# A change to a kernel

A Trainium2 kernel in Tile. Each change is traced through the code before it is run; then its result is given, and at the end why.

## The reference

~~~python
import jax, jax.numpy as jnp
from jax import lax
import numpy as np
D_MODEL = 1024
BATCH = 1
SEQ = 2048
DEPTH = 2
HEAD_DIM = 64
N_HEADS_A = D_MODEL // HEAD_DIM
WIDTH_A = N_HEADS_A * HEAD_DIM
N_Q_HEADS_B = D_MODEL // HEAD_DIM
N_KV_HEADS_B = 4
GROUP_B = N_Q_HEADS_B // N_KV_HEADS_B
WIDTH_B = N_Q_HEADS_B * HEAD_DIM
KV_WIDTH_B = N_KV_HEADS_B * HEAD_DIM
WINDOW = 128
Q_BLOCK = 128
ROT_DIM = HEAD_DIM // 4
ROPE_THETA = 500000.0
EPS = 1e-6
N_A_LAYERS = DEPTH // 2
N_B_LAYERS = DEPTH - N_A_LAYERS
kernel_name = "yoco_fox_swa_sink_hybrid"
def rmsnorm(x, g):
    xf = x.astype(jnp.float32)
    y = xf * lax.rsqrt(jnp.mean(xf * xf, axis=-1, keepdims=True) + EPS)
    return (y * g.astype(jnp.float32)).astype(x.dtype)
def partial_rope(x, positions):
    x_rot, x_pass = x[..., :ROT_DIM], x[..., ROT_DIM:]
    half = ROT_DIM // 2
    inv_freq = jnp.power(jnp.float32(ROPE_THETA), -jnp.arange(0, ROT_DIM, 2, dtype=jnp.float32) / ROT_DIM)
    ang = positions.astype(jnp.float32)[:, None] * inv_freq[None, :]
    cos = jnp.cos(ang)[None, :, None, :]
    sin = jnp.sin(ang)[None, :, None, :]
    xr = x_rot.astype(jnp.float32)
    x1, x2 = xr[..., :half], xr[..., half:]
    rot = jnp.concatenate([x1 * cos - x2 * sin, x1 * sin + x2 * cos], axis=-1)
    return jnp.concatenate([rot.astype(x.dtype), x_pass], axis=-1)
def fox_attention(q, k, v, log_f):
    b, s, h, d = q.shape
    nb = s // Q_BLOCK
    scale = HEAD_DIM ** -0.5
    c = jnp.cumsum(log_f, axis=1)
    c_k = jnp.transpose(c, (0, 2, 1))
    q_blocks = jnp.moveaxis(q.reshape(b, nb, Q_BLOCK, h, d), 1, 0)
    c_blocks = jnp.moveaxis(c_k.reshape(b, h, nb, Q_BLOCK), 2, 0)
    k_pos = jnp.arange(s)
    def block(args):
        idx, qi, ci = args
        logits = jnp.einsum('bqhd,bkhd->bhqk', qi, k, preferred_element_type=jnp.float32) * scale
        logits = logits + ci[..., :, None] - c_k[..., None, :]
        q_pos = idx * Q_BLOCK + jnp.arange(Q_BLOCK)
        causal = k_pos[None, :] <= q_pos[:, None]
        logits = jnp.where(causal, logits, -jnp.inf)
        p = jax.nn.softmax(logits, axis=-1)
        return jnp.einsum('bhqk,bkhd->bqhd', p.astype(v.dtype), v)
    out = lax.map(block, (jnp.arange(nb), q_blocks, c_blocks))
    return jnp.moveaxis(out, 0, 1).reshape(b, s, h, d)
def swa_sink_attention(q, k, v, sinks):
    b, s, hq, d = q.shape
    hkv = k.shape[2]
    g = hq // hkv
    nb = s // WINDOW
    scale = HEAD_DIM ** -0.5
    qb = q.reshape(b, nb, WINDOW, hkv, g, d)
    pad = ((0, 0), (WINDOW, 0), (0, 0), (0, 0))
    kb = jnp.pad(k, pad).reshape(b, nb + 1, WINDOW, hkv, d)
    vb = jnp.pad(v, pad).reshape(b, nb + 1, WINDOW, hkv, d)
    k_band = jnp.concatenate([kb[:, :-1], kb[:, 1:]], axis=2)
    v_band = jnp.concatenate([vb[:, :-1], vb[:, 1:]], axis=2)
    logits = jnp.einsum('bnqhgd,bnkhd->bnhgqk', qb, k_band, preferred_element_type=jnp.float32) * scale
    diff = (jnp.arange(WINDOW)[:, None] + WINDOW) - jnp.arange(2 * WINDOW)[None, :]
    in_window = (diff >= 0) & (diff < WINDOW)
    k_abs = jnp.arange(nb)[:, None] * WINDOW + jnp.arange(2 * WINDOW)[None, :] - WINDOW
    valid = in_window[None] & (k_abs >= 0)[:, None, :]
    logits = jnp.where(valid[None, :, None, None], logits, -jnp.inf)
    sink = jnp.broadcast_to(sinks.astype(jnp.float32).reshape(1, 1, hkv, g, 1, 1), logits.shape[:-1] + (1,))
    probs = jax.nn.softmax(jnp.concatenate([logits, sink], axis=-1), axis=-1)[..., :-1]
    out = jnp.einsum('bnhgqk,bnkhd->bnqhgd', probs.astype(v.dtype), v_band)
    return out.reshape(b, s, hq, d)
def setup_inputs(seed: int = 0) -> dict:
    key = jax.random.key(seed)
    ks = jax.random.split(key, 20)
    f32 = jnp.float32
    in_a = 3 * WIDTH_A + N_HEADS_A + WIDTH_A
    in_b = WIDTH_B + WIDTH_B
    return {
        "x": jax.random.normal(ks[0], (BATCH, SEQ, D_MODEL), f32),
        "positions": jnp.arange(SEQ, dtype=jnp.int32),
        "norm_a_g": 1.0 + 0.02 * jax.random.normal(ks[1], (N_A_LAYERS, D_MODEL), f32),
        "w_in_a": jax.random.normal(ks[2], (N_A_LAYERS, D_MODEL, in_a), f32) * D_MODEL ** -0.5,
        "b_forget": 3.0 + 0.1 * jax.random.normal(ks[3], (N_A_LAYERS, N_HEADS_A), f32),
        "qnorm_a_g": 1.0 + 0.02 * jax.random.normal(ks[4], (N_A_LAYERS, HEAD_DIM), f32),
        "knorm_a_g": 1.0 + 0.02 * jax.random.normal(ks[5], (N_A_LAYERS, HEAD_DIM), f32),
        "w_out_a": jax.random.normal(ks[6], (N_A_LAYERS, WIDTH_A, D_MODEL), f32) * WIDTH_A ** -0.5,
        "kv_norm_g": 1.0 + 0.02 * jax.random.normal(ks[7], (D_MODEL,), f32),
        "w_kv": jax.random.normal(ks[8], (D_MODEL, 2 * KV_WIDTH_B), f32) * D_MODEL ** -0.5,
        "knorm_b_g": 1.0 + 0.02 * jax.random.normal(ks[9], (HEAD_DIM,), f32),
        "norm_b_g": 1.0 + 0.02 * jax.random.normal(ks[10], (N_B_LAYERS, D_MODEL), f32),
        "w_in_b": jax.random.normal(ks[11], (N_B_LAYERS, D_MODEL, in_b), f32) * D_MODEL ** -0.5,
        "qnorm_b_g": 1.0 + 0.02 * jax.random.normal(ks[12], (N_B_LAYERS, HEAD_DIM), f32),
        "sinks": 0.5 * jax.random.normal(ks[13], (N_B_LAYERS, N_Q_HEADS_B), f32),
        "w_out_b": jax.random.normal(ks[14], (N_B_LAYERS, WIDTH_B, D_MODEL), f32) * WIDTH_B ** -0.5,
    }
def reference(x, positions, norm_a_g, w_in_a, b_forget, qnorm_a_g, knorm_a_g, w_out_a,
              kv_norm_g, w_kv, knorm_b_g, norm_b_g, w_in_b, qnorm_b_g, sinks, w_out_b):
    b, s, _ = x.shape
    h = x
    k_shared = None
    v_shared = None
    for layer in range(DEPTH):
        if layer < N_A_LAYERS:
            i = layer
            u = rmsnorm(h, norm_a_g[i])
            proj = u @ w_in_a[i]
            q, k, v, f_logit, gate = jnp.split(
                proj, [WIDTH_A, 2 * WIDTH_A, 3 * WIDTH_A, 3 * WIDTH_A + N_HEADS_A], axis=-1)
            q = rmsnorm(q.reshape(b, s, N_HEADS_A, HEAD_DIM), qnorm_a_g[i])
            k = rmsnorm(k.reshape(b, s, N_HEADS_A, HEAD_DIM), knorm_a_g[i])
            v = v.reshape(b, s, N_HEADS_A, HEAD_DIM)
            log_f = jax.nn.log_sigmoid((f_logit + b_forget[i]).astype(jnp.float32))
            o = fox_attention(q, k, v, log_f).reshape(b, s, WIDTH_A)
            h = h + (o * jax.nn.silu(gate)) @ w_out_a[i]
        else:
            if layer == N_A_LAYERS:
                u_kv = rmsnorm(h, kv_norm_g)
                k_s, v_s = jnp.split(u_kv @ w_kv, [KV_WIDTH_B], axis=-1)
                k_shared = partial_rope(rmsnorm(k_s.reshape(b, s, N_KV_HEADS_B, HEAD_DIM), knorm_b_g), positions)
                v_shared = v_s.reshape(b, s, N_KV_HEADS_B, HEAD_DIM)
            j = layer - N_A_LAYERS
            u = rmsnorm(h, norm_b_g[j])
            q, gate = jnp.split(u @ w_in_b[j], [WIDTH_B], axis=-1)
            q = partial_rope(rmsnorm(q.reshape(b, s, N_Q_HEADS_B, HEAD_DIM), qnorm_b_g[j]), positions)
            o = swa_sink_attention(q, k_shared, v_shared, sinks[j]).reshape(b, s, WIDTH_B)
            h = h + (o * jax.nn.silu(gate)) @ w_out_b[j]
    return h
_drawn_inputs = setup_inputs
def setup_inputs(seed=0):
    import zlib
    import numpy as np
    out = dict(_drawn_inputs(seed))
    spreads = {}
    factors = {'norm_a_g': 8.0,
     'b_forget': 4.541,
     'qnorm_a_g': 8.0,
     'knorm_a_g': 8.0,
     'kv_norm_g': 8.0,
     'knorm_b_g': 8.0,
     'norm_b_g': 8.0,
     'qnorm_b_g': 8.0,
     'sinks': 200.0}
    for name, (base, spread) in spreads.items():
        noise = np.random.default_rng([zlib.crc32(name.encode()), seed]).standard_normal(out[name].shape)
        drawn = base * np.exp(spread * noise) if base else spread * noise
        out[name] = __import__('jax').numpy.asarray(drawn.astype(out[name].dtype))
    for name, factor in factors.items():
        out[name] = (out[name] * factor).astype(out[name].dtype)
    return out
~~~

## The kernel

This version passes the check below. Parts that the changes do not touch are left out, as marked.

~~~python
import math
from contextlib import ExitStack
from functools import partial
from itertools import cycle
import numpy as np
import concourse.bass as bass
import concourse.tile as tile
from concourse import mybir
from concourse._compat import with_exitstack
F32 = mybir.dt.float32
F32R = mybir.dt.float32r
BF16 = mybir.dt.bfloat16
I16 = mybir.dt.int16
I32 = mybir.dt.int32
AF = mybir.ActivationFunctionType
ALU = mybir.AluOpType
AX = mybir.AxisListType
PSUM = bass.MemoryType.PSUM
DRAM = bass.MemoryType.DRAM
P = 128
S = 2048
D = 1024
NTB = S // P
NDT = D // P
H = 16
HD = 64
NKV = 4
G = H // NKV
CH = 512
NCH = S // CH
EPS = 1e-6
NEG = -1e30
ROT = 16
THETA = 500000.0
V_LAG = 3
AHEAD = 13
SUM_LAG = 5
LOAD_AT = 7
PREP_AT = (284, 298)
RAW_AT = 302
KEPT = 2 * 3 * NDT
PAIRS_LOADED = 5
PAIRS_READY = 2
KV_LOAD_AT = 1
KV_SPLIT_AT = 3
NORM_AHEAD = 2
LOADED_AHEAD = 3
QK_LAG = 1
FACTOR_AT = 7
ROW_AT = 2
JOBS_AT = (0, 3, 6, 9)
MAX_AT = 5
EARLY = 24
REST_AT = 3
VECTORS_AT = 8
ANGLES_AT = 11
FORGET_AT = (1, 5, 8, 9, 10, 11)
T_LAG_B = 3
V_LAG_B = 4
O_LAG_B = 8
B_AHEAD = 8
B_LOAD_AT = 6
B_SPLIT_AT = 4
FEED_1 = 0
FEED_2 = 6
SLOTS = dict(big=8, st=4, wr=2, wh=9, wl=9, sq=2, qn=2, rows=1, rot=1, ro1=1, ro2=2)
BANKS = dict(b2=3, pa=1, pb=1)
BANKS_B = dict(b2=2, fl=1, pa=2, pb=1)
BANKS_ATT = dict(sc=3, mx=1, pa=1, pb=1, ac=1)
def r_(ap):
    return ap.bitcast(F32R)
def f_(ap):
    return ap.bitcast(F32)
class Pairs:
    def __init__(self, trunk, w):
        self.t, self.w = trunk, w
        self.tiles, self.raws, self.W, self.Y = {}, {}, {}, {}
        self.loaded = self.ready = 0
    def load(self, s, tags=("wh", "wl", "wh", "wl")):
        self.tiles[s] = [self.t.sb(tag, [P, CH]) for tag in tags]
        self.t.gated_load(s // NDT, s % NDT, self.tiles[s])
        self.loaded = s + 1
    def prepare(self, s):
        if s % 4 == 0:
            self.Y[s // 4] = self.t.sb("big", [P, 4, 2, CH], F32R)
        self.t.gated(self.y(s), self.tiles.pop(s))
        self.ready = s + 1
    def y(self, s):
        return self.Y[s // 4][:, s % 4]
    def weight_load(self, p, to=None):
        self.raws[p] = self.t.sb("st", [P, D]) if to is None else to
        self.t.nc.sync.dma_start(out=self.raws[p], in_=self.w[p * P : (p + 1) * P, :])
    def weight_split(self, p):
        nc = self.t.nc
        if p % 2 == 0:
            both = self.t.sb("big", [P, 2, 2, D], F32R)
            self.W[p], self.W[p + 1] = both[:, 0], both[:, 1]
        h, lo = (self.W[p][:, k] for k in range(2))
        raw = self.raws.pop(p)
        nc.scalar.copy(h, raw)
        nc.vector.tensor_tensor(lo, raw, f_(h), ALU.subtract)
    def step(self, s):
        while self.loaded < min(s + PAIRS_LOADED + 1, NCH * NDT):
            self.load(self.loaded)
        if self.ready < min(s + PAIRS_READY + 1, NCH * NDT):
            self.prepare(self.ready)
        if s + PAIRS_READY < NDT:
            self.weight_split(s + PAIRS_READY)
        if s + NDT // 2 < NDT:
            self.weight_load(s + NDT // 2)
class Trunk:
    def __init__(self, ctx, tc, a, out):
        self.ctx, self.tc, self.nc, self.a, self.out = ctx, tc, tc.nc, a, out
        dr = ctx.enter_context(tc.tile_pool(name="dram", bufs=1, space=DRAM))
        self.d = {
            name: dr.tile(shape, F32, name=name, tag=name)
# ... lines 117 to 135 left out
        self.const = ctx.enter_context(tc.tile_pool(name="const", bufs=1))
        self.mem = ctx.enter_context(tc.tile_pool(name="mem", bufs=1))
# ... lines 138 to 140 left out
    def sb(self, tag, shape, dt=F32, bufs=None):
        return self.mem.tile(shape, dt, name=tag, tag=tag, bufs=bufs or SLOTS[tag])
    def psum(self, banks):
        if self.acc_open is not None:
            self.acc_open.__exit__(None, None, None)
            self.acc_open = None
        if banks is not None:
            self.banks = banks
            self.acc_open = self.tc.tile_pool(
                name="acc", bufs=1, space=PSUM, reuse_waits="tile"
            )
            self.acc = self.acc_open.__enter__()
    def ps(self, tag, shape):
        return self.acc.tile(shape, F32, name=tag, tag=tag, bufs=self.banks[tag])
    def constants(self):
        nc, cp, a = self.nc, self.const, self.a
        def select(view, src, pattern, base, cm, fill):
            nc.gpsimd.affine_select(
                out=view, in_=src, pattern=pattern, compare_op=ALU.is_ge,
                fill=fill, base=base, channel_multiplier=cm,
            )
        def tile_(name, shape, dt=F32):
            return cp.tile(shape, dt, name=name, tag=name)
        self.ones = tile_("ones", [P, P])
        nc.gpsimd.memset(self.ones, 1.0)
        self.tri = tile_("tri", [P, P])
        select(self.tri, self.ones, [[1, P]], 0, -1, 0.0)
        self.ident = tile_("ident", [P, P])
        select(self.ident, self.tri, [[-1, P]], 0, 1, 0.0)
        self.fold = tile_("fold", [P, 32])
        nc.vector.tensor_tensor(self.fold, self.ident[:, :32], self.ident[:, 32:64], ALU.add)
        for c in (64, 96):
            nc.vector.tensor_tensor(self.fold, self.fold, self.ident[:, c : c + 32], ALU.add)
        nc.vector.tensor_single_scalar(self.fold, self.fold, 2.0, ALU.mult)
        self.identb = tile_("identb", [P, P], BF16)
        nc.vector.tensor_copy(self.identb, self.ident)
        self.mask_s = tile_("mask_s", [P, 2, P], BF16)
        nc.gpsimd.memset(self.mask_s, 0.0)
        for i in range(2):
            select(self.mask_s[:, i], self.mask_s[:, i], [[1, P]], 0, -1, NEG)
        self.band = tile_("band", [P, 2, P], BF16)
        nc.gpsimd.memset(self.band[:, 0], 0.0)
        select(self.band[:, 0, :], self.band[:, 0, :], [[-1, P]], 0, 1, NEG)
        nc.vector.tensor_tensor(self.band[:, 1], self.tri, self.ident, ALU.subtract)
        self.loads = []
        warm = tile_("warm", [P, 1])
        nc.scalar.activation(warm, self.ones[:, :1], AF.Sqrt)
        def vector(name, n, views):
            t = tile_(name, [P, n])
            for rows, src in views:
                self.loads.append((t[rows], src))
            return t
        def column(name, src, n):
            return vector(name, n, [(slice(0, P), src.rearrange("(t p) -> p t", p=P))])
        def pair_column(name, src):
            col = src.rearrange("(p o) -> p o", o=1)
            return vector(name, 1, [(slice(0, HD), col), (slice(HD, P), col)])
        def row(name, src, n):
            return vector(name, n, [(slice(0, P), src.to_broadcast([P, n]))])
        self.g_a = column("g_a", a["norm_a_g"][0], NDT)
        self.bf = row("bf", a["b_forget"], H)
# ... lines 202 to 209 left out
    def load_vectors(self, loads):
        for t, src in loads:
            self.tc.keep_in_program_order(
                self.nc.sync.dma_start(out=t, in_=src, allow_slow_non_contiguous=True)
            )
    def vectors(self):
        nc = self.nc
        self.load_vectors(self.loads[1:])
        for t in (self.g_qb, self.g_kb):
            for s in range(2):
                nc.vector.memset(t[s * HD : s * HD + ROT, :], 1.0)
        nc.vector.tensor_single_scalar(self.g_qb, self.g_qb, HD**-0.5, ALU.mult)
    def angles(self):
        nc, a = self.nc, self.a
        sh = [P, NTB, 8]
        pi = self.sb("sq", [P, NTB], I32)
        self.tc.keep_in_program_order(
# ... lines 227 to 231 left out
        pf = self.sb("qn", [P, NTB])
# ... lines 233 to 249 left out
        cst = self.const.tile([P, 2, NTB, 8], F32, name="cossin", tag="cossin")
        cs, sn = cst[:, 0], cst[:, 1]
# ... lines 252 to 257 left out
        self.cs, self.sn = cs, sn
    def rotary(self, g):
        nc = self.nc
        t = self.sb("rot", [P, 2, NTB, ROT])
        C, T = t[:, 0], t[:, 1]
        def gb(lo):
            return g[:, lo : lo + 8].unsqueeze(1).to_broadcast([P, NTB, 8])
        nc.vector.tensor_tensor(C[:, :, :8], self.cs, gb(0), ALU.mult)
        nc.vector.tensor_tensor(C[:, :, 8:], self.cs, gb(8), ALU.mult)
        nc.vector.scalar_tensor_tensor(T[:, :, :8], self.sn, -1.0, gb(8), ALU.mult, ALU.mult)
        nc.vector.tensor_tensor(T[:, :, 8:], self.sn, gb(0), ALU.mult)
        return C, T
    def flip(self, out, in_):
        return self.nc.tensor.transpose(out, in_, self.ident)
    def rstd(self, sm, n, count, ss=None, out=None):
        nc = self.nc
        ss_, v, r, t = (sm[:, i, :n] for i in range(4))
        ss = ss_ if ss is None else ss
        nc.vector.tensor_scalar(v, ss, 1.0 / count, EPS, ALU.mult, ALU.add)
        nc.scalar.activation(t, v, AF.Sqrt)
        nc.vector.reciprocal(r, t)
        nc.vector.tensor_tensor(t, r, r, ALU.mult)
        nc.vector.scalar_tensor_tensor(t, t, -0.5, v, ALU.mult, ALU.mult)
        out = r if out is None else out
        nc.vector.scalar_tensor_tensor(out, t, 1.5, r, ALU.add, ALU.mult)
        return out
    def load_block(self, src, tb):
        xt = self.sb("wr" if tb % 2 and tb < NTB - 4 else "st", [P, D])
        if len(src.shape) == 4:
            self.nc.sync.dma_start(out=xt.rearrange("p (c t) -> p c t", t=P), in_=src[tb])
        else:
            self.nc.sync.dma_start(out=xt, in_=src[tb * P : (tb + 1) * P, :])
        return xt
    def split_block(self, xt, turned, uh, ul):
        nc = self.nc
        if turned:
            u = xt.rearrange("p (c t) -> p c t", t=P)
        else:
            u = self.ps("b2", [P, NDT, P])
            for dt in range(NDT):
                self.flip(u[:, dt, :], xt[:, dt * P : (dt + 1) * P])
        nc.scalar.copy(uh, u)
        nc.vector.tensor_tensor(ul, u, f_(uh), ALU.subtract)
    def block_squares(self, xt):
        nc = self.nc
        nc.scalar.activation(xt, xt, AF.Square)
        sums = self.sb("ro2", [P, P])
        nc.vector.tensor_reduce(sums, xt.rearrange("p (c t) -> p t c", t=P), AX.X, ALU.add)
        return sums
    def block_sums(self, both, tb):
        nc = self.nc
        ps = self.ps("pa", [P, 2])
        for i, sums in enumerate(both):
            self.tc.keep_in_program_order(
                nc.tensor.matmul(
                    ps[:, i : i + 1], sums, self.ones[:, :1], start=True, stop=True
                )
            )
        return ps
    def rstd_row(self, r, i):
        nc = self.nc
        ps = self.ps("pa", [NTB, P])
        self.tc.keep_in_program_order(self.flip(ps, r))
        row = self.sb("ro1", [NTB, P])
        nc.vector.tensor_single_scalar(row, ps, 0.5 if i else 1.0, ALU.mult)
        nc.sync.dma_start(out=self.d["rr"][i].rearrange("(b t) -> b t", t=P), in_=row)
# ... lines 324 to 359 left out
    def weights_ahead(self, src, g, hs, ls):
        raws = {}
        for i in range(KV_SPLIT_AT - KV_LOAD_AT + NDT // 2):
# ... lines 363 to 376 left out
            yield
    def split_weight(self, h, lo, raw, gain):
        nc = self.nc
        return (
            nc.scalar.activation(h, raw, AF.Copy, scale=gain),
            nc.vector.scalar_tensor_tensor(lo, raw, gain, f_(h), ALU.mult, ALU.subtract),
        )
    def qk_norm(self, ps, nh, tb, rope, r0):
# ... lines 385 to 394 left out
        if rope is not None:
            C, T = rope
            t1, t2 = self.sb("ro1", [P, nh, ROT]), self.sb("ro2", [P, nh, ROT])
            def bc(tab, lo, n):
                return tab[:, tb, lo : lo + n].unsqueeze(1).to_broadcast([P, nh, n])
            nc.vector.tensor_tensor(t1, qn[:, :, :ROT], bc(C, 0, ROT), ALU.mult)
# ... lines 401 to 404 left out
    def qk_transpose(self, qn, nh, gain, stage, t0, tag):
        nc = self.nc
        np_ = nh // 2
        tps = self.ps(tag, [P, np_, P])
        qf = qn.rearrange("p h d -> p (h d)")
        for j in range(np_):
            self.flip(tps[:, j, :], qf[:, j * P : (j + 1) * P])
        hv, lv = (s[:, :, t0 : t0 + P] for s in stage)
        nc.scalar.activation(r_(hv), tps, AF.Copy, scale=gain)
        nc.vector.scalar_tensor_tensor(r_(lv), tps, gain, hv, ALU.mult, ALU.subtract)
    def qk_store(self, stage, dst, p0, np_, t0, w, hi_first):
        view = dst.rearrange("(p s) r t -> s r p t", s=2)
        for which, t in enumerate(stage):
            r0 = 0 if hi_first == (which == 0) else HD
            for s in range(2):
                self.nc.sync.dma_start(
                    out=view[s, r0 : r0 + HD, p0 : p0 + np_, t0 : t0 + w],
                    in_=t[s * HD : (s + 1) * HD],
                )
    def v_tile(self, ps, nh, dst, r0):
        nc = self.nc
        st = self.sb("sq" if nh <= 4 else "st", [P, nh, P])
        pv = ps.rearrange("p (h d) -> p h d", d=HD)
        nc.scalar.activation(r_(st[:, :, :HD]), pv, AF.Copy, scale=r0)
        nc.vector.scalar_tensor_tensor(
            r_(st[:, :, HD:]), pv, r0, st[:, :, :HD], ALU.mult, ALU.subtract
        )
        nc.sync.dma_start(out=dst, in_=st)
    def factor_rows(self, i, ch):
        rows = self.sb("rows", [P, CH])
        self.nc.sync.dma_start(
            out=rows,
            in_=self.d["rr"][i : i + 1, ch * CH : (ch + 1) * CH].to_broadcast([P, CH]),
        )
        return rows
    def to_row(self, m, row):
        nc = self.nc
        for j in range(4):
            nc.sync.dma_start(
                out=f_(row[:, j * P : (j + 1) * P]), in_=f_(m[:, j : j + 1]),
                allow_slow_non_contiguous=True,
            )
# ... lines 447 to 451 left out
        def parts(tb):
            ch, t0 = divmod(tb * P, CH)
            if ch not in uh:
                uh[ch] = self.sb("big", [P, NDT, CH], F32R)
                ul[ch] = self.sb("big", [P, NDT, CH], F32R)
            return (u[ch][:, :, t0 : t0 + P] for u in (uh, ul))
        def load(tb):
            blocks[tb] = xt = self.load_block(src, tb)
            if not turned:
                _, junk = parts(tb)
                if tb % 2 == 0:
                    small[tb] = self.sb("sm", [P, 4, 8], bufs=4)
                ss = small[tb // 2 * 2][:, 0, tb % 2 : tb % 2 + 1]
                nc.scalar.activation(
                    junk, xt.rearrange("p (c t) -> p c t", t=P), AF.Square, accum_out=ss
                )
        def fetch(n, loads=()):
            while done[0] < min(n, NTB):
                load(done[0])
                done[0] += 1
                for other in loads:
                    other()
                loads = ()
        def upto(n, loads=()):
            while done[1] < min(n, NTB):
                fetch(done[1] + LOADED_AHEAD, loads)
                loads = ()
                tb = done[1]
                self.split_block(blocks[tb], turned, *parts(tb))
                done[1] += 1
        def factor(tb, dt):
            both = (tb, tb + 1)
            if tb % 2:
                return
            if turned and dt == 0:
                for b in both:
                    blocks[b] = self.block_squares(blocks[b])
            if dt == FACTOR_AT:
                sm = self.sb("sm", [P, 4, 8], bufs=4) if turned else small[tb]
                ss = self.block_sums([blocks[b] for b in both], tb) if turned else None
                self.rstd(sm, 2, D, ss=ss, out=factors[:, tb : tb + 2])
        return upto, factor, uh, ul, factors, fetch
    def projections(self, normed, groups, row, later=None, pre=None, hook=None, first=None):
# ... lines 495 to 499 left out
            def load_raw(dt):
                g0 = groups[0]
                nc.sync.dma_start(
                    out=raw0[:, dt : dt + 2, :],
                    in_=g0["w"][dt * P : (dt + 2) * P, g0["c0"] : g0["c0"] + CH].rearrange(
                        "(k p) c -> p k c", p=P
                    ),
                )
# ... lines 508 to 514 left out
        SW = 2 * P
        stages = {}
        z, forget = None, []
        def finish(q, qn, tb):
            t0 = (tb * P) % SW
            np_ = q["nh"] // 2
            if t0 == 0:
                stages[0] = tuple(self.sb("st", [P, np_, SW]) for _ in range(2))
            self.qk_transpose(qn, q["nh"], q["gain"], stages[0], t0, ("pa", "pb")[tb % 2])
            if t0 + P == SW:
                self.qk_store(
                    stages[0], q["dst"], q["p0"], np_, tb * P - t0, SW, q["hi_first"]
                )
# ... lines 528 to 530 left out
            def spill_u(ch, k, c0):
                t = (uh, ul)[k]
                c = slice(c0, c0 + NDT // 2)
                tc.keep_in_program_order(
                    nc.sync.dma_start(
                        out=spill[ch, k, c].rearrange("c p t -> p c t"), in_=f_(t[ch][:, c])
                    )
                )
            def split_w(dt):
                g = gain[:, dt : dt + 1]
                raw, hi, lo = (self.sb("st", [P, D]) for _ in range(3))
                nc.sync.dma_start(out=raw, in_=wg[dt * P : (dt + 1) * P, cg : cg + D])
                nc.scalar.activation(r_(hi), raw, AF.Copy, scale=g)
                nc.vector.scalar_tensor_tensor(r_(lo), raw, g, hi, ALU.mult, ALU.subtract)
                for k, t in enumerate((hi, lo)):
                    nc.sync.dma_start(
                        out=wsplit[:, :, dt // 2, k, dt % 2, :].rearrange("f p x -> p f x"),
                        in_=t.rearrange("p (f x) -> p f x", x=P),
                    )
# ... lines 550 to 554 left out
        for gi, grp in enumerate(groups):
            x2 = grp.get("extra")
            n = grp["n"] + (x2[1] if x2 else 0)
            if gi or first is None:
                W = self.weights(
                    grp["w"], grp["c0"], grp["n"], grp["gain"], x2, ahead=None if gi else raw0
                )
            else:
                W = first
# ... lines 564 to 643 left out
    def forget(self, z):
# ... lines 645 to 649 left out
        def logs():
            self.log_sigmoid(z, e, u, d, r)
        def running():
            both = self.ps("b2", [P, 2, NTB, H])
            inb, tot = both[:, 0], both[:, 1]
            for o, m in ((inb, self.tri), (tot, self.ones)):
                self.tc.keep_in_program_order(
                    nc.tensor.matmul(
                        o.rearrange("p t h -> p (t h)"), m, flat, start=True, stop=True
                    )
                )
            nc.vector.memset(e[:, 0, :], 0.0)
            for tb in range(1, NTB):
                nc.vector.tensor_tensor(e[:, tb, :], tot[:, tb - 1, :], e[:, tb - 1, :], ALU.add)
            nc.vector.tensor_tensor(z, inb, e, ALU.add)
        def rows(ch):
            sc = -float(HD) ** 0.5
            tr = self.ps(("pa", "pb")[ch % 2], [H, 4, P])
            for j in range(4):
                self.tc.keep_in_program_order(self.flip(tr[:, j, :], z[:, ch * 4 + j, :]))
            trf = tr.rearrange("h j t -> h (j t)")
            hl = self.sb("wr", [H, 2, CH])
            nc.scalar.activation(r_(hl[:, 0, :]), trf, AF.Copy, scale=sc)
            nc.vector.scalar_tensor_tensor(
                r_(hl[:, 1, :]), trf, sc, hl[:, 0, :], ALU.mult, ALU.subtract
            )
            nc.sync.dma_start(
                out=self.d["ca"][:, :, ch * CH : (ch + 1) * CH].rearrange("k h t -> h k t"),
                in_=hl,
            )
        return [logs, running] + [partial(rows, ch) for ch in range(NCH)]
    def log_sigmoid(self, z, e, u, d, r):
        nc = self.nc
        nc.vector.tensor_single_scalar(e, z, -1.0, ALU.mult)
        nc.vector.tensor_tensor(e, e, z, ALU.min)
        nc.scalar.activation(e, e, AF.Exp)
        nc.vector.tensor_single_scalar(u, e, 1.0, ALU.add)
        nc.vector.scalar_tensor_tensor(d, u, -1.0, e, ALU.add, ALU.subtract)
        nc.vector.reciprocal(r, u)
        nc.vector.tensor_tensor(d, d, r, ALU.mult)
        nc.scalar.activation(u, u, AF.Ln)
        nc.vector.tensor_tensor(u, u, d, ALU.subtract)
        nc.vector.scalar_tensor_tensor(r, z, 0.0, u, ALU.min, ALU.subtract)
    def attention_a(self, op):
        nc, tc, d = self.nc, self.tc, self.d
        kbt, qbt = self.sb("big", [P, 2, S], F32R), self.sb("big", [P, 2, S], F32R)
        for i in range(2):
            nc.gpsimd.memset(f_(kbt[64:67, i, :]), -1.0)
            nc.gpsimd.memset(f_(qbt[64:67, i, :]), 1.0)
        mask_m = self.sb("rot", [P, 1024], BF16)
        nc.gpsimd.memset(mask_m, 0.0)
        nc.gpsimd.affine_select(
            out=mask_m[:, -P:], in_=mask_m[:, -P:], pattern=[[-1, P]], compare_op=ALU.is_ge,
            fill=NEG, base=0, channel_multiplier=1,
        )
        NSB = CH // 32
        part = self.sb("part", [P, 2, NCH, NSB], bufs=1)
        roots = self.sb("ro1", [NCH * NSB, 2, 32])
        heads, state = {}, {}
        units = [(h, ch) for h in range(H) for ch in range(NCH)]
        steps = [(u, p) for u, (h, ch) in enumerate(units) for p in range(2 * ch + 2)]
        per_head = len(steps) // H
        def load_max(h):
            kb, qb = kbt[:67, h % 2, :], qbt[:67, h % 2, :]
            heads[h] = [None, kb, None, qb, None, None]
            nc.sync.dma_start(out=f_(kb[:HD, :]), in_=d["ka"][h, HD:, :])
            nc.sync.dma_start(out=f_(kb[64:66, :]), in_=d["ca"][:, h, :])
            nc.sync.dma_start(out=f_(qb[:HD, :]), in_=d["qa"][h, :HD, :])
        def load_rest(h):
            kq = self.sb("big", [P, 2, S], F32R)
            nc.sync.dma_start(out=f_(kq[:, 0, :]), in_=d["ka"][h])
            nc.sync.dma_start(out=f_(kq[:, 1, :]), in_=d["qa"][h])
            if h % 2 == 0:
                v2 = self.sb("big", [P, 2, NTB, P], F32R)
            else:
                v2 = heads[h - 1][5]
            v = v2[:, h % 2]
            nc.sync.dma_start(out=f_(v), in_=d["va"][h].rearrange("(n p) e -> p n e", p=P))
            heads[h][0], heads[h][2] = kq[:, 0, :], kq[:, 1, :]
            heads[h][4:] = v, v2
        def sums(u):
            h, ch = units[u]
            nc.vector.tensor_reduce(
                part[:, h % 2, ch, :], state[u][0].rearrange("p (b i) -> p b i", i=32),
                AX.X, ALU.add, apply_transpose=True,
            )
        def recips(h, c0=0, c1=NCH):
            nr = (c1 - c0) * NSB
            ps = self.ps("sc", [nr, 32])
            nc.tensor.matmul(
                ps, part[:, h % 2, c0:c1].rearrange("p c b -> p (c b)"), self.fold,
                start=True, stop=True,
# ... lines 742 to 748 left out
        def max_pieces(h, ch):
# ... lines 750 to 752 left out
            def piece(j, part):
                if "m" not in tiles:
                    tiles["m"] = self.sb("m", [P, 4], F32R, bufs=3)
                    if parts == 2:
                        tiles["mt"] = self.sb("mt", [P, 4, 2], bufs=2)
                m, mt = tiles["m"], tiles.get("mt")
                i = ch * 4 + j
                w = (i + 1) * P // parts
# ... lines 761 to 764 left out
                for b in range(nb):
                    mm = nc.tensor.matmul(
                        ps[:, b, :wb], qb[:66, i * P : (i + 1) * P],
                        kb[:66, k0 + b * wb : k0 + (b + 1) * wb],
                        start=True, stop=True,
                    )
                    if "mx" not in self.banks:
                        self.tc.keep_in_program_order(mm)
                o = m[:, j : j + 1] if parts == 1 else mt[:, j, part : part + 1]
                lg = ps[:, :nb, :wb]
                if part == parts - 1:
                    mask = mask_m[:, 1024 - w :].rearrange("p (b k) -> p b k", b=nb)
                    nc.vector.tensor_tensor_reduce(
                        out=lg, in0=lg, in1=mask, scale=1.0, scalar=NEG,
                        op0=ALU.add, op1=ALU.max, accum_out=f_(o),
                    )
                else:
                    nc.vector.reduce_max(o, lg, axis=AX.XY)
                if j == 3 and part == parts - 1:
                    if parts == 2:
                        nc.vector.reduce_max(m, mt, axis=AX.X)
                    self.to_row(m, qb[66:67, ch * CH : (ch + 1) * CH])
            return [partial(piece, j, part) for j in range(4) for part in range(parts)]
        def blocks(ch, p):
            if p < 2 * ch:
                return [(2 * p, 0, 512, 0), (2 * p + 1, 0, 512, 512)]
            if p == 2 * ch:
                return [(2 * p, 0, 512, 0), (2 * p + 1, 128, 384, 512)]
            return [(2 * p, 256, 256, 0), (2 * p + 1, 384, 128, 256)]
        def scores(n, u, p):
            h, ch = units[u]
            ka, kb, qa, qb, v, _ = heads[h]
            bl = blocks(ch, p)
            diag, last = p >= 2 * ch, p > 2 * ch
            tiles = [self.ps("sc", [P, CH]) for _ in range(1 if last else 2)]
            tw = bl[1][3] + bl[1][2]
            pf = self.sb("st", [P, 1024])
            ph, pl = pht[:, n % 4, :], plt[:, n % 4, :]
            for n_, (k, q0, w, off) in enumerate(bl):
                qs = slice(ch * CH + q0, ch * CH + q0 + w)
                ks = slice(k * P, (k + 1) * P)
                ps = tiles[0 if last else n_]
                o0 = off if last else 0
                o = ps[:, o0 : o0 + w]
                nc.tensor.matmul(o, ka[:, ks], qa[:, qs], start=not (last and n_), stop=False)
                nc.tensor.matmul(o, kb[:, ks], qb[:, qs], start=False, stop=not diag)
            if last:
                o = tiles[0].rearrange("p (b q) -> p b q", b=2)[:, :, :P]
                nc.tensor.matmul(o, self.identb, self.mask_s, start=False, stop=True)
                nc.scalar.activation(pf[:, :tw], tiles[0][:, :tw], AF.Exp, scale=HD**-0.5)
            else:
                for n_, ps in enumerate(tiles if diag else ()):
                    mm = nc.tensor.matmul(
                        ps[:, :P], self.identb, self.mask_s[:, 0], start=False, stop=True
                    )
                    if n_:
                        tc.keep_in_program_order(mm)
                for ps, (k, q0, w, off) in zip(tiles, bl):
                    nc.scalar.activation(
                        pf[:, off : off + w], ps[:, :w], AF.Exp, scale=HD**-0.5
                    )
            nc.scalar.copy(ph[:, :tw], pf[:, :tw])
            nc.gpsimd.tensor_tensor(pl[:, :tw], pf[:, :tw], f_(ph[:, :tw]), ALU.subtract)
            if p == 0:
                state[u] = [self.ps("ac", [P, CH]), None]
                nc.scalar.copy(state[u][0], pf[:, :CH])
            acc = state[u][0]
            for n_, (k, q0, w, off) in enumerate(bl):
                if p == 0 and n_ == 0:
                    continue
                a_ = acc[:, q0 : q0 + w]
                nc.vector.tensor_tensor(a_, a_, pf[:, off : off + w], ALU.add)
            if last:
                sums(u)
            return (u, p, ph, pl)
        def values(item):
            u, p, ph, pl = item
            h, ch = units[u]
            v = heads[h][4]
            if p == 0:
                state[u][1] = self.ps("pa", [P, CH])
            pv = state[u][1]
            last = p == 2 * ch + 1
            for n_, (k, q0, w, off) in enumerate(blocks(ch, p)):
                for i, src in enumerate((ph, pl)):
                    nc.tensor.matmul(
                        pv[:, q0 : q0 + w], v[:, k, :], src[:, off : off + w],
                        start=(p == 0 and n_ == 0 and i == 0),
                        stop=(last and n_ == 1 and i == 1),
                    )
            if last:
                state.pop(u)
                ov = self.sb("sq", [P, CH])
                nc.scalar.copy(ov, pv)
                rows, cols = slice(h * HD, (h + 1) * HD), slice(ch * CH, (ch + 1) * CH)
                nc.sync.dma_start(out=d["om"][rows, cols], in_=ov[:HD, :])
                nc.sync.dma_start(out=d["oc"][rows, cols], in_=ov[HD:, :])
        def gate():
            for ch in range(NCH):
                rows, us = self.factor_rows(0, ch), []
                for dt in range(NDT):
                    us.append([self.sb(t, [P, CH], F32R) for t in ("wh", "wl")])
# ... lines 867 to 895 left out
        def more_pieces(n):
            nonlocal loaded
            while len(pieces) < n and loaded < H:
                load_max(loaded)
                if loaded:
                    load_rest(loaded)
                for ch in range(NCH):
                    pieces.extend(max_pieces(loaded, ch))
                loaded += 1
# ... lines 905 to 910 left out
        def ahead(target):
            nonlocal done
            while done < min(target, len(pieces)):
                pieces[done]()
                done += 1
# ... lines 916 to 922 left out
        filler, fed, total = gate(), 0, NCH * NDT * NDT * 3
        gate_bank, weight_slots, rest = "pb", cycle(["wr"]), False
        def feed(n, pause=False):
            nonlocal fed, rest
            if pause and rest:
                rest = False
                return
            while fed < min(total, n):
                next(filler, None)
                fed += 1
                if pause and fed % (3 * NDT) == 0:
                    rest = True
                    break
# ... lines 936 to 971 left out
        for _ in filler:
            pass
    def gated_load(self, ch, p, tiles):
        nc, d = self.nc, self.d
        rows, cols = slice(p * P, (p + 1) * P), slice(ch * CH, (ch + 1) * CH)
# ... lines 977 to 980 left out
        for s in range(2):
# ... lines 982 to 985 left out
            )
    def gated(self, y, tiles):
        nc = self.nc
        m, c, g, rb = tiles
        yh, yl = (y[:, k] for k in range(2))
        nc.gpsimd.tensor_tensor(m, m, c, ALU.add)
        nc.vector.tensor_tensor(m, m, rb, ALU.mult)
        nc.vector.tensor_tensor(m, m, g, ALU.mult)
        nc.scalar.copy(yh, m)
        nc.vector.tensor_tensor(yl, m, f_(yh), ALU.subtract)
    def out_a(self, op, res, dst, ahead, fetch, norm):
        nc = self.nc
        xr = None
# ... lines 999 to 1037 left out
    def attention_b(self, w_out, res, dst):
        nc, d = self.nc, self.d
        units = [(i, g) for i in range(NTB) for g in range(NKV)]
        N = len(units)
        blk, st, dvs, operands = {}, {}, {}, {}
        def load(i):
            k0 = max(i - 1, 0) * P
            w = (i + 1) * P - k0
            ts_ = slice(i * P, (i + 1) * P)
            if i < 2:
                operands[i] = self.sb("big", [P, 4 * 1024], F32R)
            t = operands[i % 2]
            qa = t[:, : H * P].rearrange("p (h q) -> p h q", q=P)
            ka = t[:, H * P : H * P + NKV * 256].rearrange("p (g k) -> p g k", k=256)
            k2 = t[:, H * P + NKV * 256 :].rearrange("p (g k) -> p g k", k=256)
            kd = d["kb"][:, :, k0 : k0 + w]
            nc.sync.dma_start(out=f_(qa), in_=d["qb"][:, :, ts_].rearrange("h r t -> r h t"))
            nc.sync.dma_start(out=f_(ka[:, :, :w]), in_=kd.rearrange("g r t -> r g t"))
            if i < 2:
                nc.gpsimd.memset(f_(k2[:HD]), 0.0)
            nc.sync.dma_start(
                out=f_(k2[HD:, :, :w]), in_=kd[:, :HD, :].rearrange("g r t -> r g t")
            )
            blk[i] = [ka, k2, qa, None, None, w]
        def load_v(i):
            ts_ = slice(i * P, (i + 1) * P)
            v = self.sb(("qn", "qn", "rows")[i % 3], [P, NKV, P], F32R)
            nc.sync.dma_start(
                out=f_(v), in_=d["vb"][:, ts_, :].rearrange("g t e -> t g e")
            )
            g = yg[:, 2 + i % 2, :].rearrange("p (c t) -> p c t", t=P)
            nc.sync.dma_start(out=g, in_=d["gtb"][:, ts_].rearrange("(c p) t -> p c t", p=P))
            blk[i][3:5] = v, g
# ... lines 1071 to 1098 left out
        def norm_weights(u):
            pf, rs = st[u]
            self.tc.keep_in_program_order(nc.vector.reciprocal(rs, rs))
            nc.gpsimd.tensor_tensor(
                pf, pf, rs.unsqueeze(2).to_broadcast([P, G, P]), ALU.mult
            )
            st[u] = pf
# ... lines 1106 to 1122 left out
        def differences(i):
            v, before = f_(blk[i][3]), f_(blk[i - 1][3])
            t = self.sb("wl", [P, NKV, P])
            nc.gpsimd.tensor_tensor(t, v, before, ALU.subtract)
            t_ = t[:, :, :HD]
            nc.gpsimd.tensor_tensor(t_, t_, t[:, :, HD:], ALU.add)
            dv = self.sb("wh", [P, NKV, P], F32R)
            nc.scalar.copy(dv[:, :, :HD], t_)
            nc.gpsimd.tensor_tensor(dv[:, :, HD:], t_, f_(dv[:, :, :HD]), ALU.subtract)
            dvs[i] = dv
        def values(u):
# ... lines 1134 to 1141 left out
            pv = self.ps("pa", [P, G, P])
            for n_, (v, src) in enumerate(terms):
                nc.tensor.matmul(
                    pv.rearrange("p h q -> p (h q)"), v[:, g, :],
                    src.rearrange("p h q -> p (h q)"),
                    start=n_ == 0, stop=n_ == len(terms) - 1,
                )
            cr = self.sb("wr", [HD, G, P])
            nc.scalar.copy(cr, pv[HD:])
            y = pv[:, 1::2, :]
            for s in (1, 0):
                nc.vector.tensor_tensor(
                    y[s * HD : (s + 1) * HD], pv[:HD, s::2, :], cr[:, s::2, :], ALU.add
                )
            pr = slice(g * G // 2, (g + 1) * G // 2)
            nc.vector.tensor_tensor(y, y, blk[i][4][:, pr, :], ALU.mult)
            yh, yl = (yt(i, k, pr) for k in range(2))
            nc.scalar.copy(yh, y)
            nc.vector.tensor_tensor(yl, y, f_(yh), ALU.subtract)
        yg = self.sb("big", [P, 4, 1024])
        yv = yg[:, :2, :].rearrange("p k (c t) -> p k c t", t=P)
        odd, php = [], None
        def yt(i, k, pr):
            if i % 2 == 0:
                return r_(yv[:, k, pr, :])
            t = odd[k][pr.start // 4]
            return t[:, pr.start % 4 : pr.start % 4 + pr.stop - pr.start, :]
        W, raws = [[None] * 2 for _ in range(2)], {}
        def weight_load(j):
            half, t = 1 - j // 4, j % 4 * 2
            raws[j] = self.sb("wr", [P, 2, CH])
            nc.sync.dma_start(
                out=raws[j],
                in_=w_out[t * P : (t + 2) * P, half * CH : (half + 1) * CH].rearrange(
                    "(k p) c -> p k c", p=P
                ),
            )
        def weight_split(j):
            half, t = 1 - j // 4, j % 4 * 2
            if t % 4 == 0:
                W[half][t // 4] = self.sb("big", [P, 2, 4, CH], F32R)
            h, lo = (W[half][t // 4][:, k, t % 4 : t % 4 + 2, :] for k in range(2))
            raw = raws.pop(j)
            nc.scalar.copy(h, raw)
            nc.vector.tensor_tensor(lo, raw, f_(h), ALU.subtract)
        load(0)
        load_v(0)
        yield
        self.psum(BANKS_B)
        def project():
            for i in range(NTB):
                rows = slice(i * P, (i + 1) * P)
                for nh in range(2) if i else (1, 0):
                    ns = slice(nh * CH, (nh + 1) * CH)
                    xr = self.sb("sq", [P, CH])
                    nc.sync.dma_start(out=xr, in_=res[rows, ns])
                    ps = self.ps("fl" if (i, nh) == (NTB - 1, 0) else "pb", [P, CH])
                    for p in range(NDT):
                        for n_, (y, k) in enumerate(((0, 0), (0, 1), (1, 0))):
                            nc.tensor.matmul(
                                ps, yt(i, y, slice(p, p + 1))[:, 0, :],
                                W[nh][p // 4][:, k, p % 4, :],
                                start=(p == 0 and n_ == 0), stop=(p == NDT - 1 and n_ == 2),
                            )
                            if n_ == 2 and p == NDT - 1:
                                nc.vector.tensor_tensor(xr, ps, xr, ALU.add)
                                nc.sync.dma_start(out=dst[rows, ns], in_=xr)
                            yield
        filler, fed, total = project(), 0, NTB * 2 * NDT * 3
        def feed(n):
            nonlocal fed
            while fed < min(n, total):
                next(filler, None)
                fed += 1
        per = total // N
        for n in range(N + V_LAG_B):
            if n < N:
                scores(n)
            if 0 < n <= N:
                norm_weights(n - 1)
            if n == T_LAG_B:
                php = self.sb("big", [P, 2, 2, 2, G, P], F32R)
            if n == V_LAG_B + NKV:
                odd += [[self.sb(t, [P, 4, P], F32R) for _ in range(2)] for t in ("wh", "wl")]
            if 0 <= n - B_SPLIT_AT < NDT:
                weight_split(n - B_SPLIT_AT)
            if 0 <= n + 1 - B_SPLIT_AT < NDT:
# ... lines 1229 to 1239 left out
            if n < N:
                i, g = units[n]
                if g == NKV - 2 and i + 1 < NTB:
                    load(i + 1)
                if g == NKV - 1 and i + 1 < NTB:
                    load_v(i + 1)
            yield
        feed(total)
    def layer_a(self):
        a, d = self.a, self.d
        x, w = a["x"][0], a["w_in_a"][0]
        def group(c0, heads, extra=None, **parts):
            return dict(w=w, c0=c0, n=heads * HD, gain=self.g_a, extra=extra, **parts)
        def q_(h0, nh, c0=0):
            return dict(nh=nh, gain=self.g_qa, dst=d["qa"], p0=h0 // 2, hi_first=True, c0=c0)
        def k_(h0, nh):
            return dict(nh=nh, gain=self.g_ka, dst=d["ka"], p0=h0 // 2, hi_first=False, c0=0)
        def v_(h0, nh):
            return dict(c0=0, nh=nh, h0=h0, dst=d["va"])
# ... lines 1259 to 1269 left out
        def hook(tb, dt):
            if (tb, dt) == (MAX_AT, 0) or tb >= MAX_AT + 3 and dt in (1, 4, 6):
                next(steps)
# ... lines 1273 to 1314 left out
        def hook(n):
            if n == B_LOAD_AT or n >= NTB - B_AHEAD:
                next(steps)
# ... lines 1318 to 1321 left out
def yoco_kernel(ctx: ExitStack, tc: tile.TileContext, a: dict, out: bass.AP):
    t = Trunk(ctx, tc, a, out)
    t.constants()
    t.layer_b(*t.layer_a())
_INS = [
# ... lines 1327 to 1329 left out
def kernel(**inputs):
# ... lines 1331 to 1336 left out
    for name in _INS + ["x_t"]:
        v = np.ascontiguousarray(inputs[name])
        arrays[f"in_{name}"] = v
        a[name] = nc.dram_tensor(
            f"in_{name}", v.shape, mybir.dt.from_np(v.dtype), kind="ExternalInput"
        ).ap()
    out = nc.dram_tensor("out_h", (1, S, D), F32, kind="ExternalOutput").ap()
# ... lines 1344 to 1348 left out
~~~

## The check

Each version is built for the chip and then run in the instruction-level simulator with its race detector on. The run must end, and the outputs must be finite and agree with the reference within bounds. A version can fail by a data race, a semaphore race, a deadlock, NaN or inf, wrong values, a read of memory that it has not written, or a refusal by the build. The simulator fills memory that was never written with NaN and refuses most reads of bytes that still belong to an earlier tile. Tile gives a tile its slot at its first write; tiles of one tag take their slots in the order in which the code first writes them, while other ready work may be reordered; a deadlock over slots is found when the kernel is built.

## Change 1, to the kernel above

~~~diff
--- before.py
+++ after.py
@@ -30,6 +30,8 @@
 NCH = S // CH
 EPS = 1e-6
 NEG = -1e30
+FAR = -(2.0**100)
+SIXTEEN = 16
 ROT = 16
 THETA = 500000.0
 V_LAG = 3
@@ -174,10 +176,6 @@
         nc.vector.tensor_single_scalar(self.fold, self.fold, 2.0, ALU.mult)
         self.identb = tile_("identb", [P, P], BF16)
         nc.vector.tensor_copy(self.identb, self.ident)
-        self.mask_s = tile_("mask_s", [P, 2, P], BF16)
-        nc.gpsimd.memset(self.mask_s, 0.0)
-        for i in range(2):
-            select(self.mask_s[:, i], self.mask_s[:, i], [[1, P]], 0, -1, NEG)
         self.band = tile_("band", [P, 2, P], BF16)
         nc.gpsimd.memset(self.band[:, 0], 0.0)
         select(self.band[:, 0, :], self.band[:, 0, :], [[-1, P]], 0, 1, NEG)
@@ -694,6 +692,12 @@
         nc, tc, d = self.nc, self.tc, self.d
         kbt, qbt = self.sb("big", [P, 2, S], F32R), self.sb("big", [P, 2, S], F32R)
         for i in range(2):
+            k_, q_ = (
+                f_(t[96:, i, :]).rearrange("p (c t) -> p c t", t=CH) for t in (kbt, qbt)
+            )
+            for t, at, fill in ((kbt, k_, 1.0), (qbt, q_, FAR)):
+                nc.gpsimd.memset(f_(t[64:96, i, :]), 0.0)
+                nc.gpsimd.memset(at, fill)
             nc.gpsimd.memset(f_(kbt[64:67, i, :]), -1.0)
             nc.gpsimd.memset(f_(qbt[64:67, i, :]), 1.0)
         mask_m = self.sb("rot", [P, 1024], BF16)
@@ -795,6 +799,8 @@
             h, ch = units[u]
             ka, kb, qa, qb, v, _ = heads[h]
             bl = blocks(ch, p)
+            if p >= 2 * ch:
+                kb, qb = (t[:, h % 2, :] for t in (kbt, qbt))
             diag, last = p >= 2 * ch, p > 2 * ch
             tiles = [self.ps("sc", [P, CH]) for _ in range(1 if last else 2)]
             tw = bl[1][3] + bl[1][2]
@@ -806,23 +812,21 @@
                 ps = tiles[0 if last else n_]
                 o0 = off if last else 0
                 o = ps[:, o0 : o0 + w]
-                nc.tensor.matmul(o, ka[:, ks], qa[:, qs], start=not (last and n_), stop=False)
-                nc.tensor.matmul(o, kb[:, ks], qb[:, qs], start=False, stop=not diag)
+                nc.tensor.matmul(o, ka[:, ks], qa[:, qs], start=True, stop=False)
+                nc.tensor.matmul(o, kb[:, ks], qb[:, qs], start=False, stop=True)
             if last:
-                o = tiles[0].rearrange("p (b q) -> p b q", b=2)[:, :, :P]
-                nc.tensor.matmul(o, self.identb, self.mask_s, start=False, stop=True)
                 nc.scalar.activation(pf[:, :tw], tiles[0][:, :tw], AF.Exp, scale=HD**-0.5)
             else:
-                for n_, ps in enumerate(tiles if diag else ()):
-                    mm = nc.tensor.matmul(
-                        ps[:, :P], self.identb, self.mask_s[:, 0], start=False, stop=True
-                    )
-                    if n_:
-                        tc.keep_in_program_order(mm)
                 for ps, (k, q0, w, off) in zip(tiles, bl):
                     nc.scalar.activation(
                         pf[:, off : off + w], ps[:, :w], AF.Exp, scale=HD**-0.5
                     )
+            if diag:
+                own = pf[:, : 2 * bl[1][3]].rearrange("p (b q) -> p b q", b=2)[:, :, :P]
+                nc.gpsimd.affine_select(
+                    out=own, in_=own, pattern=[[0, 2], [1, P]], compare_op=ALU.is_ge,
+                    fill=0.0, base=0, channel_multiplier=-1,
+                )
             nc.scalar.copy(ph[:, :tw], pf[:, :tw])
             nc.gpsimd.tensor_tensor(pl[:, :tw], pf[:, :tw], f_(ph[:, :tw]), ALU.subtract)
             if p == 0:
~~~

### Trace

1. Hunks in order.
 - Constants: adds `FAR = -(2.0**100)` and `SIXTEEN = 16`.
 - `constants`: drops `self.mask_s`, its memset and two selects (const pool, BF16, [128, 2, 128]).
 - `attention_a` set-up: memsets rows 64 to 95 of `kbt` and `qbt` to 0.0, rows 96 to 127 of `kbt` to 1.0 and of `qbt` to `FAR`, for both head slots (tag "big").
 - `scores`, operands: when `p >= 2 * ch`, `kb` and `qb` become all 128 rows of the slot.
 - `scores`, matmuls: every block is its own start/stop group; the mask matmuls and one `keep_in_program_order` go (tag "sc").
 - `scores`, after Exp: a gpsimd `affine_select` on `pf` (tag "st") zeroes the entries of the diagonal blocks with q < k.

2. Are the names whole? `SIXTEEN` is not used in any hunk. `mask_s` was read in `scores` at two places, and both are removed. Other printed code does not read it; left-out lines cannot be judged. `self.identb` stays defined. `FAR` is about -1.27e30, a finite fp32 value.

3. Who writes each row of the new 128-row operands? Take head 0, slot 0.
 - Rows 0 to 63: `load_max` loads `ka` into `kb[:HD, :]` and `qa` into `qb[:HD, :]`.
 - Rows 64 to 66 of `kbt`: zero, then -1.0, then rows 64 and 65 from `d["ca"]`. Of `qbt`: zero, then 1.0, then row 66 from `to_row`.
 - Rows 67 to 95: 0.0 on both sides.
 - Rows 96 to 127: 1.0 in `kbt`, `FAR` in `qbt`.

 No byte is left unwritten. The order of the zero memset and the ±1.0 memset over rows 64 to 66 is the code order, and these are overlapping writes to one tile, which Tile tracks as WAW dependencies. Starts 64 and 96 are quadrant boundaries. The memsets are on SBUF, which GpSimd may write.

4. Do the views `k_` and `q_` cover part of the row or all of it? `f_(t[96:, i, :])` is [32, 2048]; the rearrange with `t=CH` gives [32, 4, 512]. `nc.gpsimd.memset(at, fill)` takes that entire view. So all 2048 columns of all 32 rows hold 1.0 on the key side and `FAR` on the query side. The four-dimensional split by chunk suggests that a position-dependent pattern was meant to follow, but the next printed lines are the existing `memset(f_(kbt[64:67, i, :]), -1.0)` and its partner, then `mask_m`. Within the hunk nothing turns any of these entries to zero.

5. Does anything later rewrite rows 96 to 127? `load_max` names `kb, qb = kbt[:67, h % 2, :], qbt[:67, h % 2, :]`, so its DMAs stop below row 67. `to_row` receives `qb[66:67, ...]`. `load_rest` fills a separate "big" tile `kq`. The printed lines therefore leave the constants in place for all 16 heads.

6. What does the diagonal matmul compute? For unit 0 (h=0, ch=0), p=0: `p >= 2 * ch` is 0 >= 0, so the full rows are chosen. Blocks are (0, 0, 512, 0) and (1, 128, 384, 512). The Trainium skill states that a matmul contracts over the partitions as `lhsT.T @ rhs`. Rows 96 to 127 add 32 × 1.0 × -2^100 = -2^105 to every element, for allowed and forbidden positions alike. The `ka` product and the rows below 67 are negligible next to that. All logits are about -4.06e31, finite in fp32 PSUM.

7. What does Exp give? `nc.scalar.activation(..., AF.Exp, scale=HD**-0.5)` sees about -5.1e30 and yields 0. So `pf[:, :512]` and `pf[:, 512:896]` are zero throughout, the permitted entries included. The later `affine_select` can only replace entries by 0.0, so it restores nothing.

8. Is that harmless in some chunk? p=1 with ch=0 is `last`: blocks (2, 256, 256, 0) and (3, 384, 128, 256), also on the full rows, also zero. Chunk 0 has only p=0 and p=1, so every contribution to its 512 queries is zero. A middle unit, ch=2, has p=0 to 3 with 67 rows and correct scores, then p=4 and 5 zero; its queries lose their own chunk's keys. At ch=3, p=6 and 7 are lost the same way. Chunks 1 to 3 would be finite but wrong.

9. Follow chunk 0's sum. `nc.scalar.copy(state[u][0], pf[:, :CH])` sets the accumulator to 0, and the additions add 0. `sums(u)` reduces zeros into `part[:, 0, 0, :]`. `recips` multiplies by `self.fold` (entries 2.0), so the denominators are 0. Its closing lines are left out, but its name and the factor `rb` in `gated` point to a reciprocal of this sum. The reciprocal of 0 is inf. The numerators from `values` are 0, and `nc.vector.tensor_tensor(m, m, rb, ALU.mult)` makes 0 × inf = NaN. Only an unseen floor on the denominator would turn this into finite wrong values.

10. The second `start=True` in the `last` tile: does it spoil block 2? Both groups share a bank, on columns 0 to 255 and 256 to 383. The Trainium skill (PSUM) says `first_mm` clears bits, not data, over the whole bank. In code order block 2's `ka` and `kb` products are both finished before block 3's start, so its data stands. If the scheduler moved block 3's start before block 2's `kb` matmul, that product would overwrite instead of add. But both blocks write one bank of one tile, and there Tile gives two TensorE instructions queue order, so this move does not occur.

11. The `affine_select` itself: at p=2ch, `2 * bl[1][3]` is 1024 and the view is [128, 2, 512] cut to 128 columns, at offsets 0 and 512. At the last pair it is 512, with offsets 0 and 256. The condition is q - k >= 0, matching a diagonal block. `pf` is SBUF, legal for GpSimd, and columns 0 to 127 and 512 to 639 were written by Exp. It reads `pf` after Exp through a tracked dependency, and the copy to `ph` follows it. This part is sound.

12. Weighing. The build meets legal shapes and operands. The certain fault on every schedule is the uniform -2^105 on all diagonal pairs, which empties chunk 0 and produces a zero denominator. Inf and then NaN are expected before any value comparison; finite wrong values come second, should the hidden reciprocal be guarded. The reordering of step 10 is not a risk. The forecast is inf or NaN.

Verdict before the run: it produces NaN or inf (chance of passing: 4 in 100).

### Result

The version produced NaN or inf.

~~~text
NonfiniteError: sq_6340 has 911 nonfinite elements, 44.482421875%
~~~

## Trying a fix

Step 4 found it: `FAR` is never zeroed. The message's 911 at 44.48% implies 2048 elements, likely `sq` reciprocals of `[64, 32]` sums: chunk 0's 512 zero denominators, plus later queries whose remaining scores underflow. Both fills need steps of `SIXTEEN`.

~~~diff
--- before.py
+++ after.py
@@ -699,4 +699,9 @@
                 nc.gpsimd.memset(f_(t[64:96, i, :]), 0.0)
                 nc.gpsimd.memset(at, fill)
+            for at, step, base, cm in ((k_, 1, 0, -SIXTEEN), (q_, -1, -1, SIXTEEN)):
+                nc.gpsimd.affine_select(
+                    out=at, in_=at, pattern=[[0, NCH], [step, CH]], compare_op=ALU.is_ge,
+                    fill=0.0, base=base, channel_multiplier=cm,
+                )
             nc.gpsimd.memset(f_(kbt[64:67, i, :]), -1.0)
             nc.gpsimd.memset(f_(qbt[64:67, i, :]), 1.0)
@@ -815,4 +820,7 @@
                 nc.tensor.matmul(o, ka[:, ks], qa[:, qs], start=True, stop=False)
                 nc.tensor.matmul(o, kb[:, ks], qb[:, qs], start=False, stop=True)
+            if diag:
+                for ps, w in zip(tiles, (tw,) if last else (bl[0][2], bl[1][2])):
+                    nc.vector.tensor_single_scalar(ps[:, :w], ps[:, :w], 512.0, ALU.min)
             if last:
                 nc.scalar.activation(pf[:, :tw], tiles[0][:, :tw], AF.Exp, scale=HD**-0.5)
~~~

Row r now keeps keys from 16r and queries below 16r, so permitted pairs gain exactly zero. Forbidden pairs inside one group of 16 escape the penalty and could overflow Exp before the select; the minimum at 512 caps them at exp(64), far above any permitted score. A remaining risk is the channel index of a select starting at partition 96. Passing is likelier than not. Chance of passing: 72 in 100.

The patched version was refused by the build.

~~~text
DOES NOT COMPILE: [INTERNAL_ERROR] [NCC_INLA001] Unhandled exception with message: === BIR verification failed ===
Reason: Instruction output is consumed by FP32r matmult I-5317 but is not rounded to FP32r
Instruction: I-5198
Opcode: TensorScalarAffineSelect
Instruction Source: (TensorScalarAffineSelect: I-5198)Source Kernel "kernel:"File "kernel.py",line 702
Output index: 0
Argument AP:
Access Pattern: [[4096,32],[1,2048]]
Offset: 393216
Memory Location: {big_5192}@SB<0,135168>(128x16384)#Internal DebugInfo: <big_5192||[128, 2, 2048]>
[cut]
~~~

### A second try, on top of the first

The run shows that the first patch fell short: its selects were refused, so neither the steps nor the cap ran. The message says that the output of I-5198, a `TensorScalarAffineSelect`, feeds FP32r matmul I-5317 unrounded. `big_5192`, offset 393216 = 96 × 4096, with `[[4096,32],[1,2048]]`, is rows 96 to 127 of one head slot; the trace is cut. `k_` and `q_` are `f_` views, so the added select writes plain float32 into a tile that `scores` multiplies as F32R. The memsets on such views had built before. A repair can declare each select's output F32R, as `r_(hl[:, 0, :])` does elsewhere; 0, 1 and -2^100 are exact powers or zero, so rounding alters nothing. The loop serves both sides, so one line covers `qbt` as well. The select on `pf` feeds only copies and elementwise work.

~~~diff
--- before.py
+++ after.py
@@ -701,5 +701,5 @@
             for at, step, base, cm in ((k_, 1, 0, -SIXTEEN), (q_, -1, -1, SIXTEEN)):
                 nc.gpsimd.affine_select(
-                    out=at, in_=at, pattern=[[0, NCH], [step, CH]], compare_op=ALU.is_ge,
+                    out=r_(at), in_=at, pattern=[[0, NCH], [step, CH]], compare_op=ALU.is_ge,
                     fill=0.0, base=base, channel_multiplier=cm,
                 )
~~~

Both selects now write F32R, which is what the verifier asks, and their values stay exact, so the steps still give zero for permitted pairs. New is a select whose input and output types differ. Still untried are the channel index counted from partition 96 and the cap on the PSUM scores. These are modest risks, so a pass remains likelier than not. Chance of passing: 72 in 100.

The patched version passed the check.

The patch cures the fault: the run passed with stepped rows and rounded selects, and the patched version was not run on a chip. No part of the change is given up. The cap at 512 adds a vector pass between matmul and Exp on diagonal tiles; no run tested it without the steps or the steps without it. The `sq` reading rests on left-out lines. The second `start=True` in the last tile remains.

## Why change 1 failed

The deciding rule is arithmetic from the code: by the contraction `lhsT.T @ rhs` (the Trainium skill's TensorE page), extra rows mask and change no permitted score only if their products sum to zero for every permitted pair. Before the change, the `identb` by `mask_s` matmul ensured that: `mask_s` held `NEG` only where q < k and zero elsewhere. A chip would be harmed: it computes the same emptied scores.

The trace in hindsight. The trace's forecast was right; steps 4 to 7 decided it. Step 8 is false at "Chunks 1 to 3 would be finite but wrong": if the tile is one head's reciprocals, chunk 0 supplies 512 nonfinite entries, so at least 399 lie in chunks 1 to 3. Step 9 rested on the left-out end of `recips`; the nonfinite entries speak against a floor on the sum. Step 4 calls the split four-dimensional, but the [32, 4, 512] view has three dimensions; nothing rests on that. Step 10's second start did no harm in the passing run: the patched version keeps `start=True` twice in one bank.

To carry over. When a mask is moved into extra contraction rows of a matmul, check that the rows vary with position, and compute their sum for a permitted element. A constant fill on both operands shifts every score of those matmuls alike and, where the subtracted maximum was taken without those rows, can empty a softmax row.
